# A change to a kernel

A Trainium2 kernel in raw Bass. Each change is traced through the code before it is run; then its result is given, and at the end why.

## The inputs

From the reference program:

~~~python
D_MODEL = 1024
BATCH = 1
SEQ = 256
DEPTH = 2
HEAD_DIM = 64
NSA_HEADS = 8
NSA_KV_HEADS = 2
NSA_GROUP = NSA_HEADS // NSA_KV_HEADS
MOBA_HEADS = 8
MIX_WIDTH = (NSA_HEADS + MOBA_HEADS) * HEAD_DIM
ROT_DIM = HEAD_DIM // 4
ROPE_THETA = 500000.0
CMP_LEN = 32
CMP_STRIDE = 16
CMP_HIDDEN = 256
SLC_BLOCK = 64
SLC_TOPN = 16
WINDOW = 512
MOBA_BLOCK = 256
MOBA_TOPK = 3
Q_BLOCK = 128
SLC_CHUNK = 128
MOBA_CHUNK = 32
D_FF = 2816
EPS = 1e-6
NEG = -1e30
FORCE_BONUS = 1e4
NSA_Q_COLS = NSA_HEADS * HEAD_DIM
NSA_KV_COLS = 3 * 2 * NSA_KV_HEADS * HEAD_DIM
NSA_GATE_COLS = NSA_HEADS * 3
MOBA_COLS = 3 * MOBA_HEADS * HEAD_DIM
IN_COLS = NSA_Q_COLS + NSA_KV_COLS + NSA_GATE_COLS + MOBA_COLS
RW_HEADS = 8
RW_HEAD_DIM = 64
RW_WIDTH = RW_HEADS * RW_HEAD_DIM
RW_DECAY_RANK = 64
RW_ICLR_RANK = 64
RW_GATE_RANK = 128
RW_COLS = 3 * RW_WIDTH + RW_DECAY_RANK + RW_ICLR_RANK + RW_GATE_RANK
RW_GN_EPS = 64e-5
RET_HEADS = 4
RET_QK_DIM = 64
RET_V_DIM = 128
RET_CHUNK = 128
def setup_inputs(seed=0):
    out = dict(first_inputs(seed))
    for name, value in second_inputs(seed + 1).items():
        if name != "x":
            out[name + "_2"] = value
    return out
def setup_inputs(seed=0):
    import zlib
    import numpy as np
    out = dict(_drawn_inputs(seed))
    spreads = {}
    factors = {'norm_ffn1': 3.579,
     'norm_mix': 4.318,
     'pos_ck': 8.0,
     'norm_ffn2': 4.128,
     'rw_w_up_2': 8.0,
     'rw_a0_2': 6.018,
     'rw_k_k_2': 4.867,
     'rw_k_a_2': 4.236,
     'rw_lnx_g_2': 5.402,
     'rw_lnx_b_2': 8.0,
     'sg_ln_g_2': 6.443,
     'sg_ln_b_2': 23.897,
     'ffn_conv_b_2': 4.942,
     'sg_b_2': 3.03}
    for name, (base, spread) in spreads.items():
        noise = np.random.default_rng([zlib.crc32(name.encode()), seed]).standard_normal(out[name].shape)
        drawn = base * np.exp(spread * noise) if base else spread * noise
        out[name] = __import__('jax').numpy.asarray(drawn.astype(out[name].dtype))
    for name, factor in factors.items():
        out[name] = (out[name] * factor).astype(out[name].dtype)
    return out
~~~

## The kernel

This version passes the check below. Parts that the changes do not touch are left out, as marked.

~~~python
from collections import Counter
from contextlib import ExitStack
import concourse.bass as bass
import numpy as np
from concourse import mybir
F32 = mybir.dt.float32
ALU = mybir.AluOpType
ACT = mybir.ActivationFunctionType
AX = mybir.AxisListType.X
P = 128
D = 1024
KT = D // P
S = 256
NT = S // P
DEPTH = 2
D_FF = 2816
# ... lines 17 to 32 left out
FF_W = 2 * P
N_CHUNK = D_FF // FF_W
# ... lines 35 to 57 left out
    at, place = 0, {}
# ... lines 59 to 81 left out
def norm_scalar(act, c, ph, t, before=None, between=None):
    s, n0 = ph.s, ph.n0
    for half in range(2):
        n, cols = 2 * t + half, slice(half * D // 2, (half + 1) * D // 2)
        if before:
            before.x_ready(act, t, half)
# ... lines 88 to 137 left out
def turned_high_scalar(act, c, banks, ph, high, of=BLOCKS):
# ... lines 139 to 142 left out
def turned_low_vector(dve, c, banks, ph, high, low, of=BLOCKS):
# ... lines 144 to 147 left out
NORM_COUNTS = dict(sumsq_ready=4, sum_ready=2, root_ready=2, rstd_ready=2, h_ready=4, turned=4, hT_high=4, hT_ready=4)
class Phase:
    prev = nxt = start = final = tables = None
# ... lines 151 to 172 left out
class FfnMemory:
    def __init__(self, at, name, place):
        part = KT * FF_W
        def block(kind, col):
            return at(f"{name}_{kind}_{col}", col, [P, part], F32R if "split" in kind else F32)[:]
        self.hT = at(f"{name}_hT_split", place["hT"], [P, 2, KT, S], F32R)
        self.act = at(f"{name}_act_split", place["act"], [P, 2, 2, 2, S], F32R)
        self.arrived = [[block(f"arrived_gate_up{slot}", col) for col in cols] for slot, cols in enumerate(place["arrived"])]
        self.arrived_down = block("arrived_down", place["arrived_down"])
        self.parts = [[[block(f"split_gate_up{slot}", col) for col in cols] for cols in place["parts"][slot]] for slot in range(2)]
        self.down_parts = [[block("split_down", col) for col in cols] for cols in place["down_parts"]]
        if "taps" in place:
            self.taps = at(f"{name}_taps", place["taps"], [P, 2, CONV_W])
def blocks(first, *shape):
    width = KT * FF_W
    if not shape:
        return first
    step = width * int(np.prod(shape[1:]))
    return [blocks(first + n * step, *shape[1:]) for n in range(shape[0])]
def ffn_phase(nc, c, phase, mem, gain, weights, factor=0.5, conv=None, turn_banks=FIRST_BANKS, row_banks=(4, 5), same_as=None):
    ph = Phase(nc, phase, "gain_loaded gate0 gate1 up0 up1 down gate_high gu_high gu_split "
                          "down_high down_split hidden_ready silu_ready product_ready act_high act_ready down_done "
# ... lines 195 to 197 left out
    hT_parts, act_parts = mem.hT, mem.act
# ... lines 199 to 202 left out
    hT = (hT_parts[:, 0], hT_parts[:, 1])
# ... lines 204 to 211 left out
    LOOPS = (N_CHUNK - LOOP0) // 2
    LAST = N_CHUNK - 1
    assert LOOP0 + 2 * LOOPS == N_CHUNK
    def tap(slot, which, f, j):
        at = (which * 2 + f) * 4 + j
        return taps[:, slot, at:at + 1]
    def arrived(part, slot):
        return mem.arrived_down if part == 2 else mem.arrived[slot][part]
    def flat(a):
        return a.rearrange("p k n -> p (k n)")
    def load_gate(sp):
        if ph.prev:
            ph.prev.free_first(sp)
        sp.dma_start(arrived(0, 0), weights[0:P, :]).then_inc(s["gate0"], 16)
    def sync(sp):
        def load_gu(i, slot, reuse):
            if reuse:
                sp.wait_ge(s["gu_split"], n0["gu_split"] + i * 2 - 2)
            for part in range(2):
                sp.dma_start(arrived(part, slot), weights[bass.ds(i * (3 * P) + part * P, P), :]
                             ).then_inc(s[gu_loaded[part][slot]], 16)
        def load_down(i, slot, reuse):
            if reuse:
                sp.wait_ge(s["down_split"], n0["down_split"] + i)
            sp.dma_start(arrived(2, slot), weights[bass.ds(i * (3 * P) + 2 * P, P), :]).then_inc(s["down"], 16)
# ... lines 237 to 249 left out
        sp.dma_start(arrived(1, 0), weights[P:2 * P, :]).then_inc(s["up0"], 16)
# ... lines 251 to 273 left out
    def scalar(act):
        def high_part(i, slot, n_loads, reuse, part):
# ... lines 276 to 278 left out
            act.activation(flat(w[part][slot][0]), arrived(part, slot), ACT.Copy).then_inc(s["gu_high"], 1)
# ... lines 280 to 282 left out
        def high_down(i, slot, reuse):
# ... lines 284 to 286 left out
            act.activation(flat(w[2][slot][0]), arrived(2, slot), ACT.Copy).then_inc(s["down_high"], 1)
        def high_first(part, h):
            act.wait_ge(s[gu_loaded[part][0]], n0[gu_loaded[part][0]] + 16)
            ks = slice(4 * h, 4 * h + 4)
            value = arrived(part, 0).rearrange("p (k n) -> p k n", k=KT)[:, ks]
# ... lines 292 to 295 left out
        def turned_high(of=BLOCKS):
            turned_high_scalar(act, c, turn_banks, ph, hT[0], of)
# ... lines 298 to 356 left out
        last_load = 16 * (N_CHUNK // 2)
# ... lines 358 to 367 left out
    def low_part(dve, i, slot, part):
        dve.wait_ge(s["gu_high"], n0["gu_high"] + i * 2 + part - 1)
        high, low = w[part][slot]
        dve.tensor_tensor(flat(low), arrived(part, slot), plain(flat(high)), ALU.subtract).then_inc(s["gu_split"], 1)
    def low_up(dve, q):
# ... lines 373 to 375 left out
        value = arrived(1, 0).rearrange("p (k n) -> p k n", k=KT)[:, ks]
        dve.tensor_tensor(low[:, ks], value, plain(high[:, ks]), ALU.subtract).then_inc(s["gu_split" if q == 3 else "up_split"], 1)
    def turned_low(dve, of):
        turned_low_vector(dve, c, turn_banks, ph, hT[0], hT[1], of)
    def low_gate(dve, h):
# ... lines 381 to 383 left out
        value = arrived(0, 0).rearrange("p (k n) -> p k n", k=KT)[:, ks]
        dve.tensor_tensor(low[:, ks], value, plain(high[:, ks]), ALU.subtract).then_inc(s["gu_split" if h else "gate_low"], 1)
# ... lines 386 to 398 left out
    def vector(dve):
# ... lines 400 to 402 left out
        def low_down(i, slot):
            dve.wait_ge(s["down_high"], n0["down_high"] + i + 1)
            high, low = w[2][slot]
            dve.tensor_tensor(flat(low), arrived(2, slot), plain(flat(high)), ALU.subtract).then_inc(s["down_split"], 1)
# ... lines 407 to 481 left out
    def tensor(pe):
        def rows(t, part, ks):
            toks = slice(t * P, (t + 1) * P)
            high, low = w[part][0]
            for k in ks:
                if part == 0 and k % 4 == 0:
                    pe.wait_ge(s["hT_ready"], n0["hT_ready"] + 2 * t + k // 4 + 1)
                last = matmul3(pe, c.ps[row_banks[t]][:, part * S:(part + 1) * S], (hT[0][:, k, toks], hT[1][:, k, toks]),
# ... lines 490 to 500 left out
        def hidden_by_rows():
            pe.wait_ge(s["gate_low"], n0["gate_low"] + 1)
            rows(0, 0, range(0, 4))
            pe.wait_ge(s["gu_split"], n0["gu_split"] + 1)
# ... lines 505 to 509 left out
            pe.wait_ge(s["gu_split"], n0["gu_split"] + 2)
# ... lines 511 to 520 left out
        def hidden(i, slot, after_first=None):
            for f in range(2):
                bank = c.ps[2 * slot + f]
                for part in range(2):
                    if after_first and f == 0 and part == 1:
                        after_first()
                    pe.wait_ge(s["gu_split"], n0["gu_split"] + i * 2 + part + 1)
                    high, low = w[part][slot]
                    for k in range(KT):
                        last = matmul3(pe, bank[:, part * S:(part + 1) * S],
                                       (high[:, k, f * P:(f + 1) * P], low[:, k, f * P:(f + 1) * P]),
                                       (hT[0][:, k, :], hT[1][:, k, :]), k == 0, k == KT - 1)
# ... lines 533 to 537 left out
        def down(i, slot, first=False):
            pe.wait_ge(s["down_split"], n0["down_split"] + i + 1)
# ... lines 540 to 553 left out
            hidden(i * 2 + LOOP0 + 1, 0)
            down(i * 2 + LOOP0, 1)
        hidden(LAST - 1, 1)
        down(LAST - 2, 0)
        hidden(LAST, 0)
        pe.wait_ge(s["down_split"], n0["down_split"] + LAST)
        pe.wait_ge(s["act_ready"], n0["act_ready"] + 2 * LAST)
        for t in range(NT if conv is not None else 1):
            for half in range(2):
                for f in range(2):
                    down_bank(1, f, t, half, False, False)
        pe.wait_ge(s["down_split"], n0["down_split"] + N_CHUNK)
        pe.wait_ge(s["act_ready"], n0["act_ready"] + 2 * N_CHUNK)
        for half in range(2):
            down_bank(0, 0, 0, half, False, False)
            down_bank(0, 1, 0, half, False, True).then_inc(s["bank_done"], 1)
        for half in range(2):
            if half and ph.nxt:
                ph.nxt.turn_first(pe)
            for f in range(2 if conv is None else 0):
                down_bank(1, f, 1, half, False, False)
            if half and ph.nxt:
                ph.nxt.turn_early(pe)
            down_bank(0, 0, 1, half, False, False)
            down_bank(0, 1, 1, half, False, True).then_inc(s["bank_done"], 1)
    def free_gain(sp):
        sp.wait_ge(s["h_ready"], n0["h_ready"] + 2 * NT)
    def free_first(sp):
        sp.wait_ge(s["gu_split"], n0["gu_split"] + 2 * N_CHUNK)
    def free_down(sp):
        sp.wait_ge(s["down_split"], n0["down_split"] + N_CHUNK)
    def free_parts(act):
        act.wait_ge(s["hidden_ready"], n0["hidden_ready"] + 2 * N_CHUNK)
    even, odd = 16 * (N_CHUNK - N_CHUNK // 2), 16 * (N_CHUNK // 2)
    ph.counts = Counter(gain_loaded=16, gate0=even, up0=even, gate1=odd, up1=odd, down=16 * N_CHUNK, gu_split=2 * N_CHUNK, gu_high=2 * N_CHUNK - 2,
                        gate_high=2, gate_low=1, up_high=2, up_split=3, rows_ready=2, rows_copied=2,
                        down_high=N_CHUNK, down_split=N_CHUNK, down_done=N_CHUNK - 2, bank_done=2 * NT, residual_done=2 * NT,
                        **{name: 2 * N_CHUNK for name in "hidden_ready silu_ready product_ready act_high act_ready".split()},
                        **NORM_COUNTS)
    ph.free_gain, ph.free_first, ph.free_second, ph.free_down, ph.free_parts = free_gain, free_first, free_first, free_down, free_parts
    ph.sync, ph.scalar, ph.vector, ph.tensor = sync, scalar, vector, tensor
    ph.vector_split, ph.vector_norm = vector_split, vector_norm
    ph.turn_early, ph.vector_between, ph.load_gate = turn_early, vector_between, load_gate
    return ph
RING = 3
UNIT = KT * 2 * P
class Ring:
    def __init__(self, ph, used, use_counts, arrived, parts):
        self.arrived, self.parts = arrived, parts
        self.s, self.n0, self.used, self.use_counts = ph.s, ph.n0, used, use_counts
    def load(self, sp, n, src):
        if n >= RING:
            sp.wait_ge(self.s["unit_split"], self.n0["unit_split"] + n - RING + 1)
        width = src.shape[1]
        sp.dma_start(self.arrived[n % RING][:, 0:width], src).then_inc(self.s[f"unit{n % RING}"], 16)
    def high(self, eng, n, width=UNIT, part=None):
        eng.wait_ge(self.s[f"unit{n % RING}"], self.n0[f"unit{n % RING}"] + 16 * (n // RING + 1))
        if n >= RING:
            eng.wait_ge(self.s[self.used], self.n0[self.used] + self.use_counts[n - RING])
        cols = slice(0, width) if part is None else slice(part * width // 4, (part + 1) * width // 4)
        eng.activation(self.parts[n % RING][0][:, cols], self.arrived[n % RING][:, cols], ACT.Copy
                       ).then_inc(self.s["unit_high"], 4 if part is None else 1)
    def low(self, eng, n, width=UNIT, part=None):
        slot = n % RING
        cols = slice(0, width) if part is None else slice(part * width // 4, (part + 1) * width // 4)
        eng.wait_ge(self.s["unit_high"], self.n0["unit_high"] + 4 * n + (4 if part is None else part + 1))
        last = eng.tensor_tensor(self.parts[slot][1][:, cols], self.arrived[slot][:, cols],
                                 plain(self.parts[slot][0][:, cols]), ALU.subtract)
        if part in (None, 3):
            last.then_inc(self.s["unit_split"], 1)
    def operand(self, n, first, width):
        return tuple(self.parts[n % RING][lo][:, first:first + width] for lo in range(2))
RING_NAMES = " unit0 unit1 unit2 unit_high unit_split"
def both(parts, *index):
    return tuple(parts[(slice(None), lo, *index)] for lo in range(2))
FIRST_BASE = 45568
N_JOBS = 20
JOBS_FIRST = 10
N_WORK = 3 * NT * 4 * NH + 3 * NT * P + NT * NH
W_UNIT = KT * (2 * P + GATE_COLS)
# ... lines 634 to 640 stand in the diff
    c.attention = at("attention", 4128, [P, 10 * S + N_WORK])
    c.branch_rows = at("branch_rows", 4128 + 10 * S + N_WORK, [P, 3, Q_COLS])
    c.wc2 = at("w_cmp2", 12320, [P, 2, 2, 2, DH])
    c.pos = at("pos", 43632 + W_UNIT, [P, 2, CJ])
    c.raw = at("raw", 12832, [P, N_TURNED, S])
    c.rot = at("rot", 17440, [P, N_ROT, S])
    c.vtok = at("v_tokens", 21024, [P, NT, 2 * P + Q_COLS])
    c.gates = at("gates", 22560, [P, NT, GATE_COLS])
    c.kc = at("k_cmp", 22608, [P, GROUPS, 16])
    c.vc = at("v_cmp_by_head", 22640, [P, NH, DH])
    widths = (UNIT, W_UNIT, UNIT)
    c.units_arrived = [at(f"mixer_arrived{n}", col, [P, w]) for n, (col, w) in enumerate(zip((23152, 43632, 25200), widths))]
    c.units_parts = [[at(f"mixer_parts{n}_{lo}", col + lo * w, [P, w], F32R)[:] for lo in range(2)] for n, (col, w) in enumerate(zip((27248, 35440, 31344), widths))]
    c.roots = at("roots", 40064, [P, S])[:]
    c.cos_rooted = at("cos_rooted", 40320, [P, S])[:]
    c.sin_rooted = at("sin_rooted", 40576, [P, S])[:]
    c.score_scale = at("score_scale", 40832, [P, NT])[:]
    c.spread = c.h[:, 1, 0:NT * P].rearrange("p (t n) -> p t n", t=NT)
    c.cos_part = c.work[:, 0:2 * S].rearrange("p (a n) -> p a n", a=2)
    c.kcols = c.h[:].rearrange("p t d -> p (t d)")[:, 0:2 * GROUPS * CJ * N_CMP].rearrange(
        "p (v j g n) -> p v j g n", v=2, g=GROUPS, j=CJ)
    hid_w = 2 * 2 * GROUPS * 16
    c.hid = c.work[:, 2 * S:2 * S + hid_w].rearrange("p (v f g n) -> p v f g n", v=2, f=2, g=GROUPS)
    c.hid_rows = c.work[:, D - P:D]
    c.hid_v = c.work[:, 2 * S + hid_w:2 * S + hid_w + 2 * NH * 16].rearrange("p (f g r n) -> p f g r n", f=2, g=GROUPS, r=REP)
Q_T, KS_T, KW_T, MQ_T, MK_T = 0, 4, 5, 6, 10
N_ROT = 14
CMP_T = N_ROT
N_TURNED = N_ROT + 4
W_IN = 2 * P + 4 * P + 2 * P + 2 * P + GATE_COLS + 3 * Q_COLS
WI_UNITS = [(n * 2 * P, 2 * P) for n in range(4)] + [(8 * P, 2 * P + GATE_COLS)]
WI_UNITS += [(10 * P + GATE_COLS + n * 2 * P, 2 * P) for n in range(6)]
def w_in_columns():
    def head(first, n):
        return list(range(first + n * DH, first + (n + 1) * DH))
    def kv(which):
        return Q_COLS + which * GROUPS * DH
    order = []
    for which in (0, 1):
        for g in range(GROUPS):
            order += head(kv(which), g)
    for j in range(REP):
        order += head(0, j) + head(0, REP + j)
    for which in (2, 4, 3, 5):
        order += head(kv(which), 0) + head(kv(which), 1)
    order += range(kv(6), IN_COLS)
    assert len(order) == W_IN
    return order
def attention_units():
    units = []
    for t in range(NT):
        units += [(t, b, r + g * REP) for b in (1, 2) for r in range(REP) for g in range(GROUPS)]
    return units + [(t, 3, h) for t in range(NT) for h in range(NH)]
NSA_COUNTS = dict(gain_loaded=16, unit0=80, unit1=80, unit2=80, pos_loaded=32, wc1_loaded=32, wc2_loaded=64,
                  hid_turned=1, hid_copied=1, pad_ready=2, unit_high=60, copied=20, gelu_ready=1, exp_ready=48, pT_ready=48, cmp_exp=1,
                  oT_high=4, unit_split=15, kcols_ready=1, sin_done=14, rotated=14, repeated=1, masked=48,
                  kv_copied=2, cmp_masked=1, cmp_max_ready=1, cmp_shifted=1, cmp_kept=1, cmp_sum_ready=1,
                  norm_step=25, cmp_pT_ready=1, branch_read=6, nsa_done=2, oT_ready=4, nsa_added=2, moba_done=2,
                  residual_done=4, projected=21, swapped=14, hid_ready=1, scored=48, kv_ready=1, p_turned=48,
                  cmp_scored=4, added=48, cmp_turned=1, cmp_summed=2, o_turned=4, nsa_out=2, out_ready=4,
                  roots_turned=1, scaled=2,
                  **{**NORM_COUNTS, "sum_ready": 1, "root_ready": 1, "rstd_ready": 2})
def nsa_phase(nc, c, gain, w_in, pos, w_c1, w_c2, w_out, same_as=None):
    ph = Phase(nc, "nsa",
                                "gain_loaded pos_loaded wc1_loaded wc2_loaded projected copied swapped sin_done rotated "
                                "kcols_ready pad_ready hid_ready gelu_ready repeated kv_ready kv_copied cmp_scored cmp_masked "
                                "cmp_max_ready cmp_shifted cmp_exp cmp_kept cmp_sum_ready cmp_turned cmp_pT_ready cmp_summed "
                                "hid_turned hid_copied scored masked exp_ready p_turned pT_ready added norm_step branch_read nsa_done moba_done o_turned "
                                "roots_turned scaled oT_high oT_ready nsa_out nsa_added out_ready residual_done" + NORM_NAMES + RING_NAMES, same_as)
    s, n0 = ph.s, ph.n0
    jobs = [(0, v * P, "both_ways", CMP_T + 2 * v) for v in range(2)]
    jobs += [(1 + j // 2, j % 2 * P, "rotate", Q_T + j) for j in range(4)]
    jobs += [(3, 0, "rotate", KS_T), (3, P, "rotate", KW_T), (4, 0, "tokens", 0), (4, 0, "tokens", 1)]
    jobs += [(5 + j // 2, j % 2 * P, "rotate", MQ_T + j) for j in range(8)]
    jobs += [(9 + half, 0, "values", 1 + half) for half in range(2)]
    N_IN = len(WI_UNITS)
    N_UNITS = N_IN + KT // 2
    assert len(jobs) == N_JOBS
    last_job = [max(i for i, job in enumerate(jobs) if job[0] == u) for u in range(N_IN)]
    ring = Ring(ph, "projected", [last + 1 for last in last_job] + [N_JOBS + 1], c.units_arrived, c.units_parts)
    rotated_jobs = [i for i, j in enumerate(jobs) if j[2] == "rotate"]
    at = 0
    def scratch(n):
        nonlocal at
        at += n
        return c.attention[:, at - n:at]
    units = attention_units()
    N_ATT = len(units)
    LAG = 3
    scores = [scratch(S) for _ in range(3)]
    BATCH = 4
    N_PLACES = 6
    probs = [scratch(S) for _ in range(4)] + [c.raw[:, n, :] for n in (KS_T, KW_T)]
    probsT = [scratch(S) for _ in range(3)] + [c.raw[:, CMP_T + n, :] for n in range(3)]
    low = scratch(NT * 4 * NH)
    total = scratch(NT * 4 * NH)
    weight = scratch(NT * 4 * NH)
    cs, cp, cpT = scratch(NT * P), scratch(NT * P), scratch(NT * P)
    c_low = scratch(NT * NH)
    parts = [c.branch_rows[:, b] for b in range(3)]
    o = c.h
    hid_bank = kv_bank = c.ps[4]
    ROOT_BANK = c.ps[5]
    KV_K, KV_V, CMP_S = 128, 192, 256
    NSA_T = 2 * NH
    MOBA = NT * NSA_T
    def n_done(t, b):
        return t * NSA_T + b * NH if b < 3 else MOBA + (t + 1) * NH
    def column(t, b, h):
        return (t * 4 + b) * NH + h
    def operands(t, b, h):
        if b == 3:
            rows = slice((h % 2) * DH, (h % 2 + 1) * DH)
            return rows, MQ_T + h // 2, MK_T + h // 2, 2 * P + h * DH
        g = h // REP
        return slice(g * DH, (g + 1) * DH), Q_T + h % REP, (KS_T, KW_T)[b - 1], (b - 1) * P + g * DH
    def job_bank(i):
        return c.ps[i % 4 if i < JOBS_FIRST else 0]
    def sum_bank(t, b):
        return c.ps[4 + b] if b < 3 else c.ps[4 + t]
    def score_place(u):
        return c.ps[1 + u % 2 * 2][:, 0:(units[u][0] + 1) * P]
    def turned_place(u):
        return c.ps[7][:, u % 2 * S:u % 2 * S + (units[u][0] + 1) * P]
    def out_bank(t, k, half):
        return c.ps[(4, 1)[half] if t == 0 and k >= 4 else (0, 2)[half]]
    def o_bank(n):
        return c.ps[(2, 6, 6, 6)[n]]
    def o_part(n):
        return n % 2, slice(n // 2 * 4, n // 2 * 4 + 4)
    N_PIECES = 24
    def job_of_piece(p):
        return (JOBS_FIRST + p // 2, p % 2 == 1) if p < 16 else (N_JOBS - 2 + (p - 16) // 4, p % 4 == 3)
    def width(n):
        return KT * WI_UNITS[n][1] if n < N_IN else 2 * D
    PIECE_AT = {u: p for p, u in enumerate(u for u in range(MOBA) if u % 4 != 3)}
    ENDS_AT = {u: job_of_piece(p)[0] for u, p in PIECE_AT.items() if job_of_piece(p)[1]}
    TURN_AT = {u + 1: job for u, job in ENDS_AT.items() if job < N_JOBS - 2}
    O_TURN = {31: 0, 40: 1, 47: 2}
    READ_AT = {12: (0, 1), 17: (0, 0), 20: (0, 2), 28: (1, 1), 30: (1, 0), 36: (1, 2)}
    BRANCH_ORDER = list(READ_AT.values())
    SUM_AT = {22: 0, 38: 1}
    OUT_STEPS = {34 + n: (0, n % 4, n // 4) for n in range(8)} | {44 + n: (1, n // 2, n % 2) for n in range(8)}
    SPLIT_AT = {u + q: (jobs[job][0] + RING, q) for u, job in ENDS_AT.items() if job == last_job[jobs[job][0]] for q in range(4)}
    SPLIT_AT |= {q: (jobs[JOBS_FIRST - 1][0] + RING, q) for q in range(4)}
    SPLIT_AT |= {47 + q: (N_UNITS - 1, q) for q in range(4)}
    N_STEPS = N_ATT + LAG + 1
    def sync(sp):
        prev, before = ph.prev.s, ph.prev.n0
        ph.prev.free_gain(sp)
        load_gain(sp, c, gain, s["gain_loaded"])
        at = 0
        sp.wait_ge(prev["gu_split"], before["gu_split"] + 2 * N_CHUNK - 2)
        for n in range(N_IN):
            ring.load(sp, n, w_in[:, at:at + width(n)])
            at += width(n)
            if n == RING - 1:
# ... lines 798 to 804 stand in the diff
                        sp.dma_start(c.wc2[:, kv, :, u], w_c2[kv].rearrange("(j p) n -> p j n", p=P)).then_inc(s["wc2_loaded"], 16)
            if n == RING:
                sp.wait_ge(prev["bank_done"], before["bank_done"] + 2 * NT)
                sp.dma_start(c.wc1[:, 0], w_c1[0].rearrange("(j p) n -> p j n", p=P)).then_inc(s["wc1_loaded"], 16)
        for n in range(N_IN, N_UNITS):
            ring.load(sp, n, w_out[(n - N_IN) * P:(n - N_IN + 1) * P, :])
    def gpsimd(pool):
        pool.wait_ge(ph.prev.s["act_ready"], ph.prev.n0["act_ready"] + 2 * N_CHUNK)
        pool.memset(c.hid, 0.0).then_inc(s["pad_ready"], 1)
        pool.memset(c.kc[:], 0.0).then_inc(s["pad_ready"], 1)
    def scalar(act):
        def copy_job(i):
            unit, _, kind, to = jobs[i]
            bank = job_bank(i)
            act.wait_ge(s["projected"], n0["projected"] + i + 1)
            if kind == "rotate":
                last = act.activation(c.raw[:, to, :], bank[:, 0:S], ACT.Copy)
            elif kind == "both_ways":
                act.wait_ge(s["scaled"], n0["scaled"] + i + 1)
                for g in range(GROUPS):
                    rows = slice(g * DH, (g + 1) * DH)
                    act.activation(c.raw[0:DH, to + g, :], c.raw[rows, MQ_T + i, :], ACT.Copy)
                    last = act.activation(c.raw[DH:P, to + g, 0:S - 1], c.raw[rows, MQ_T + i, 1:S], ACT.Copy)
            elif kind == "tokens":
                root = c.stat[:, 4 + to:5 + to]
                act.activation(c.gates[:, to], bank[:, 2 * P:2 * P + GATE_COLS], ACT.Sigmoid, scale=root)
                last = act.activation(c.vtok[:, to, 0:2 * P], bank[:, 0:2 * P], ACT.Copy, scale=root)
            else:
                for t in range(NT):
                    last = act.activation(c.vtok[:, t, to * S:(to + 1) * S], bank[:, t * S:(t + 1) * S], ACT.Copy,
                                          scale=c.stat[:, 4 + t:5 + t])
            last.then_inc(s["copied"], 1)
        def high_after(i):
            unit = jobs[i][0]
            if i == last_job[unit]:
                ring.high(act, unit + RING, width(unit + RING))
        def exponent(u):
            keys = (units[u][0] + 1) * P
            col = column(*units[u])
            act.wait_ge(s["masked"], n0["masked"] + u + 1)
            if u >= N_PLACES:
                act.wait_ge(s["p_turned"], n0["p_turned"] + u - N_PLACES + 1)
            act.activation(probs[u % N_PLACES][:, 0:keys], scores[u % 3][:, 0:keys], ACT.Exp, scale=-1.0,
                           bias=low[:, col:col + 1], accum_out=total[:, col:col + 1]).then_inc(s["exp_ready"], 1)
        def copy_probs(u):
            keys = (units[u][0] + 1) * P
            act.wait_ge(s["p_turned"], n0["p_turned"] + u // 2 * 2 + 2)
            if u >= N_PLACES:
                act.wait_ge(s["added"], n0["added"] + u - N_PLACES + 1)
            act.activation(probsT[u % N_PLACES][:, 0:keys], turned_place(u), ACT.Copy).then_inc(s["pT_ready"], 1)
        def o_high(n):
            t, ks = o_part(n)
            act.wait_ge(s["o_turned"], n0["o_turned"] + n + 1)
            act.wait_ge(s["projected"], n0["projected"] + N_JOBS)
            act.activation(c.hT_parts[:, 0, ks, t * P:(t + 1) * P], o_bank(n)[:].rearrange("p (k n) -> p k n", k=4),
                           ACT.Copy).then_inc(s["oT_high"], 1)
        def squares(t, half):
            n, cols = 2 * t + half, slice(half * D // 2, (half + 1) * D // 2)
            ph.prev.x_ready(act, t, half)
            act.activation(c.raw[:, 2 * n:2 * n + 2, :].rearrange("p a n -> p (a n)"), c.x[:, t, cols], ACT.Square,
                           accum_out=c.stat[:, n:n + 1]).then_inc(s["sumsq_ready"], 1)
        def first_high(*of):
            turned_high_scalar(act, c, FIRST_BANKS, ph, c.hT_parts[:, 0], of)
        ring.high(act, 0, width(0))
        root_table(act, c)
        squares(0, 0)
        squares(0, 1)
        first_high(0, 1)
        squares(1, 0)
        first_high(2)
        squares(1, 1)
        first_high(3)
        ring.high(act, 1, width(1))
        act.wait_ge(s["sum_ready"], n0["sum_ready"] + 1)
        act.activation(c.stat[:, 6:8], c.stat[:, 4:6], ACT.Sqrt, bias=c.eps, scale=1.0 / D).then_inc(s["root_ready"], 1)
        ring.high(act, 2, width(2))
        act.wait_ge(s["rstd_ready"], n0["rstd_ready"] + 1)
        act.wait_ge(s["projected"], n0["projected"] + 2)
        high_after(1)
        for i in range(JOBS_FIRST):
# ... lines 885 to 1364 left out
        self.of = {key: self.sb[:, at:at + n] for key, (at, n) in place.items()}
# ... lines 1366 to 1419 left out
def first_block(nc, c, c2, a, start, tables2, out):
    def ffn(l, name, same_as=None, **banks):
        return ffn_phase(nc, c, "ffn", c.ffn, a[f"norm_{name}"][l], a[name][l], same_as=same_as, **banks)
# ... lines 1423 to 1425 left out
    def follow(before, ph):
        before.nxt, ph.prev = ph, before
    first_map(nc, c)
    ffn1 = ffn(0, "ffn1")
# ... lines 1430 to 1432 left out
    ffn2 = ffn(0, "ffn2", ffn1, turn_banks=(3, 7, 5, 6), row_banks=(4, 7))
    follow(ffn1, nsa1)
    follow(nsa1, ffn2)
    ffn3 = ffn(1, "ffn1", ffn2)
    follow(ffn2, ffn3)
    nsa2 = nsa(1, nsa1)
    ffn4 = ffn(1, "ffn2", ffn3, turn_banks=(3, 7, 5, 6), row_banks=(4, 7))
# ... lines 1440 to 1496 left out
def final_norm_phase(nc, c, name, gain, out):
# ... lines 1498 to 1500 left out
    def sync(sp):
        sp.wait_ge(ph.prev.s["act_ready"], ph.prev.n0["act_ready"] + 2 * N_CHUNK)
# ... lines 1503 to 1559 left out
             for part in range(2) for i in range(DH // 4)]
RET_PARTNER = list(range(DH // 4, DH // 2)) + list(range(DH // 4))
PROJECT_COLS = [RET_OFF + 512, 512, 768, 1536, 0, 256, 1024, 1280, RET_OFF, RET_OFF + 256]
PROJECT_COLS += [RET_OFF + 768] + [SG_OFF + 512, SG_OFF + 768] + [RET_OFF + 1024, RET_OFF + 1280] + [SG_OFF, SG_OFF + 256]
CONV_W = 16
def second_constants():
    c = {}
    half = DH // 2
    inv = (1.0 / (np.float32(10000.0) ** np.linspace(0.0, 1.0, half, dtype=np.float32))).astype(np.float32)
    ang = np.arange(S, dtype=np.float32)[:, None] * inv[None, :]
    cos, sin = np.ones((P, S), np.float32), np.zeros((P, S), np.float32)
    for row, d in enumerate(RET_ORDER[:P]):
        i, sign = d % half, 1 if d % DH >= half else -1
        cos[row], sin[row] = np.cos(ang[:, i]), sign * np.sin(ang[:, i])
    c["ret_cos"], c["ret_sin"] = cos, sin
    gamma = 1.0 - 2.0 ** (-5.0 - np.arange(RET_H))
    j, i = np.arange(P)[:, None], np.arange(S)[None, :]
    for h in range(RET_H):
        first = np.where(i >= j, gamma[h] ** np.maximum(i - j, 0), 0)
        c[f"ret_decay{h}"] = np.concatenate([first, first[:, :P]], 1).astype(np.float32)
    s, t = np.arange(P)[:, None], np.arange(P)[None, :]
    before, until = (s < t).astype(np.float32), (s <= t).astype(np.float32)
    c["rw_mask"] = np.concatenate([before, until, before, until], 1)
    s, t = np.arange(P)[:, None] % DH, np.arange(DH)[None, :]
    c["below"] = (s > t).astype(np.float32)
    c["eye"] = (s == t).astype(np.float32)
    c["level0_t"] = ((s // 2 == t // 2) & (s % 2 < t % 2)).astype(np.float32)
    for level in range(1, LEVELS - 1):
        b = 2**level
        low = (s // (2 * b) == t // (2 * b)) & (s % (2 * b) >= b) & (t % (2 * b) < b)
        c[f"level{level}"] = low.astype(np.float32)
    s, t = np.arange(P)[:, None], np.arange(P)[None, :]
    c["same_head"] = (s // DH == t // DH).astype(np.float32)
    c["head_pair"] = (s // DH == np.arange(2)[None, :]).astype(np.float32)
    c["rw_eps"] = np.full((P, 1), 64e-5, np.float32)
    c["ones"] = np.ones((P, P), np.float32)
    return c
SECOND_BASE = 58112
def second_map(nc, c):
    def at(name, col, shape, dtype=F32):
        return nc.alloc_sbuf_tensor_at(name, shape, dtype, offset=SECOND_BASE + 4 * col)
    c.hT_parts = at("normed_T_parts", 9344, [P, 2, KT, S], F32R)
    c.vecs = at("vectors", 4096, [P, 40])
    c.mu, c.w0, c.a0, c.k_k, c.k_a, c.r_k = (c.vecs[:, a:b] for a, b in
                                             ((0, 14), (14, 18), (18, 22), (22, 26), (26, 30), (30, 34)))
    c.low_rank = at("low_rank", 4136, [P, 2 * RW_W])
    c.vt = at("rw_v_tokens", 5160, [P, NT, RW_W])
    c.ret_rot = at("ret_rot", 6184, [P, 4, S])
    c.ret_v = at("ret_v", 7208, [P, NT, RET_H * RET_V])
    c.ret_g = at("ret_g", 8232, [P, NT, RET_H * RET_V])
    c.st = at("row_stats", 9256, [P, 64])
    kept = at("rw_kept", 0, [P, 4, PAIRS * S])
    c.gt = at("rw_g_tokens", 13440, [P, NT, RW_W])
    c.bonus = at("rw_bonus", 14464, [P, NT, NH])
    c.rw_small = at("rw_small", 9320, [P, 3, PAIRS, NT])
    LOCAL = 14480
    local = at("rw_local", LOCAL, [P, 8, PAIRS * S])
    c.rw = [local[:, n] for n in range(6)] + [kept[:, n] for n in range(4)] + [local[:, n] for n in (6, 7)]
    c.kr = kept[:, 2:4].rearrange("p a n -> p (a n)").rearrange("p (j c n) -> p j c n", j=PAIRS, c=NT)
    c.ret_raw = at("ret_raw", LOCAL + 8192, [P, 4, S])
    c.thin = at("thin", LOCAL + 9224, [P, 2, S])
    c.units_arrived = [at(f"rw_project_arrived{n}", col, [P, UNIT])[:] for n, col in enumerate((36656, 38704, 40752))]
    c.units_parts = [[at(f"rw_project_parts{n}_{lo}", col, [P, UNIT], F32R)[:] for lo, col in enumerate(cols)]
                     for n, cols in enumerate(((24272, 26320), (28368, 34512), (30416, 32464)))]
    c.first_arrived = [at(f"first_project_arrived{n}", col, [P, UNIT])[:] for n, col in enumerate((28368, 40752, 36560))]
    c.first_parts = [[at(f"first_project_parts{n}_{lo}", col, [P, UNIT], F32R)[:] for lo, col in enumerate(cols)]
                     for n, cols in enumerate(((24272, 26320), (38608, 34512), (30416, 32464)))]
    c.pairs_of = at("pairs", LOCAL, [P, UNITS, 3 * P])[:]
    c.z_t = at("inverse_T", LOCAL + 6144, [P, UNITS, P])[:]
    c.inner = at("inner", LOCAL + 8192, [P, 2, 512])
    c.rhs0 = at("rw_rhs", LOCAL + 9216, [P, RW_W])
    c.sg_ws = c.inner[:, 0].rearrange("p (g n) -> p g n", g=4)
    c.sg_squares = c.inner[:, 1]
    c.sg_wsT = c.work[:, 0:RW_W].rearrange("p (g n) -> p g n", g=4)
    c.sg_ln = c.low_rank[:].rearrange("p (a n) -> p a n", a=2)
    c.z = at("inverse", 37584, [P, UNITS, P])[:]
    c.low = at("level_rows", 39632, [P, 2, 512])
    c.a_rows = at("a_rows", 34512, [P, UNITS, P])[:]
    c.y_parts = at("branches_T", 26320, [P, 2, 2, 4, S], F32R)
    c.half_arrived = [at(f"mix_arrived{n}", col, [P, HALF_UNIT])[:] for n, col in enumerate((40752, 41776, 36560))]
# ... lines 1640 to 1646 stand in the diff
class HalfUnits:
    NAMES = "half0 half1 half2 half_high half_split used"
    def __init__(self, c, s, layer):
        self.arrived, self.parts, self.s, self.layer = c.half_arrived, c.half_parts, s, layer
    def loads_of(self, n):
        in_layer = len(range(n % RING, N_HALF_UNITS, RING))
        return 16 * (self.layer * in_layer + n // RING + 1)
    def split_of(self, n):
        return self.layer * N_HALF_UNITS + n + 1
    def used_of(self, n):
        return self.layer * (N_HALF_UNITS - RING) + n + 1
    def load(self, sp, n, src):
        if n >= RING:
            sp.wait_ge(self.s["half_split"], self.split_of(n - RING))
        sp.dma_start(self.arrived[n % RING], src).then_inc(self.s[f"half{n % RING}"], 16)
    def high(self, act, n):
        act.wait_ge(self.s[f"half{n % RING}"], self.loads_of(n))
        if n >= RING:
            act.wait_ge(self.s["used"], self.used_of(n - RING))
        act.activation(self.parts[n % RING][:, 0], self.arrived[n % RING], ACT.Copy).then_inc(self.s["half_high"], 1)
    def low(self, dve, n):
        dve.wait_ge(self.s["half_high"], self.split_of(n))
        high, low = both(self.parts[n % RING])
        dve.tensor_tensor(low, self.arrived[n % RING], plain(high), ALU.subtract).then_inc(self.s["half_split"], 1)
    def operand(self, n, first, width):
        return tuple(self.parts[n % RING][:, lo, first:first + width] for lo in range(2))
def rw_project_phase(nc, c, gain, w_in, vecs, w_up, a_up, g_up, halves, mix_w, spatial, arrived, parts, half_after):
    ph = Phase(nc, "rw_project", "gain_loaded vecs_loaded low_loaded "
                               "projected copied keep_ready mixed "
                               "thin_ready small_ready z_ready kk_ready heads_summed norm_ready "
                               "swapped rotated v_turned rk_ready bonus_ready g_ready "
                               "dve_step centred exps_ready ws_loaded ln_loaded ws_turned "
                               "sg_summed sg_mean sg_squared sg_rooted" + NORM_NAMES + RING_NAMES)
    s = ph.s
    jobs = [(0, 0, "ret_v", 0)]
    jobs += [(1 + n // 2, n % 2 * P, "rw", to) for n, to in enumerate(
        [(K_, j) for j in range(4)] + [("thin", j) for j in range(2)] + [(which, j) for which in (R_, V_) for j in range(4)])]
    jobs += [(8 + j // 2, j % 2 * P, "ret", j) for j in range(4)]
    jobs += [(10 + n, 0, kind, (n + 1) % 2) for n, kind in enumerate("ret_v sg_v sg_v ret_g ret_g sg_u sg_u".split())]
    bank_of = [5, 0, 1, 6, 7, 4, 5, 0, 1, 0, 1, 4, 5, 0, 1, 4, 5, 0, 1] + [(5, 0, 1)[n % 3] for n in range(len(jobs) - 19)]
    RET = 15
    LATE = RET + 4
    LOAD_SPATIAL = 14
    N_UNITS = len(PROJECT_COLS)
    last_job = [max(i for i, job in enumerate(jobs) if job[0] == u) for u in range(N_UNITS)]
    ring = Ring(ph, "projected", [last + 1 for last in last_job], arrived, parts)
    mu_of = {K_: 4, R_: 0, V_: 8, "thin": 12}
    N_RW = 14
    rw = c.rw
    rw3 = [a.rearrange("p (j n) -> p j n", j=PAIRS) for a in rw]
    rw4 = [a.rearrange("p (j c n) -> p j c n", j=PAIRS, c=NT) for a in rw]
    kr = c.kr.rearrange("p j c (x n) -> p j c x n", x=2)
    sg = c.h[:].rearrange("p t (x n) -> p t x n", x=2)
    own = c.st[:, 0:N_RW]
    def mixed_place(to):
        which, j = to
        return c.thin[:, j, :] if which == "thin" else rw3[which][:, j]
    def mix_column(to):
        m = mu_of[to[0]] + to[1]
        return slice(m, m + 1)
    def sync(sp):
        prev, before = ph.prev.s, ph.prev.n0
        ph.prev.free_gain(sp)
        load_gain(sp, c, gain, s["gain_loaded"])
        sp.wait_ge(prev["hidden_ready"], before["hidden_ready"] + 2 * N_CHUNK - 2)
        for n in range(N_UNITS):
            ring.load(sp, n, w_in[n * P:(n + 1) * P, :])
            if n == 1:
                sp.wait_ge(prev["down_split"], before["down_split"] + N_CHUNK)
                sp.wait_ge(prev["act_ready"], before["act_ready"] + 2 * N_CHUNK)
                sp.dma_start(c.vecs[:, 0:34], vecs).then_inc(s["vecs_loaded"], 16)
                if ph.final:
                    ph.final.load(sp)
                    ph.tables.load(sp)
                sp.wait_ge(prev["bank_done"], before["bank_done"] + 2 * NT)
            if n == 2:
                sp.dma_start(c.low_rank[0:DH, 0:RW_W], w_up).then_inc(s["low_loaded"], 16)
                sp.dma_start(c.low_rank[DH:P, 0:RW_W], a_up).then_inc(s["low_loaded"], 16)
                sp.dma_start(c.low_rank[:, RW_W:], g_up).then_inc(s["low_loaded"], 16)
            if n == LOAD_SPATIAL:
# ... lines 1727 to 1739 left out
    def scalar(act):
        act.wait_ge(ph.prev.s["gu_split"], ph.prev.n0["gu_split"] + 2 * N_CHUNK)
# ... lines 1742 to 1970 left out
    def tensor(pe):
# ... lines 1972 to 1988 left out
        def project(lo, hi):
            for i in range(lo, hi):
# ... lines 1991 to 1995 left out
                before = max([j for j in range(i) if bank_of[j] == bank_of[i]], default=None)
                if before is not None:
                    if jobs[before][2] == "rw":
                        pe.wait_ge(s["mixed"], before)
                    else:
                        pe.wait_ge(s["copied"], before + 1)
# ... lines 2002 to 2111 left out
    order = [("gate", 0, 1), ("gate", 0, 2), ("gate", 1, 1), ("gate", 1, 2)]
# ... lines 2113 to 2840 left out
def second_block(nc, c, a, out, halves, rw_project):
    for l in range(DEPTH):
        scan_mix = scan_mix_phase(nc, c, a["rw_lnx_g_2"][l].rearrange("h d -> (h d)"),
                                  a["rw_lnx_b_2"][l].rearrange("h d -> (h d)"), halves[l], a["mix_w"][l])
        conv_ffn = ffn_phase(nc, c, "conv_ffn", c.conv_ffn, a["norm2_g_2"][l], a["conv_ffn"][l], 1.0, a["conv"][l])
        last = l + 1 == DEPTH
        project = final_norm_phase(nc, c, "final", a["final_g_2"], out) if last else rw_project(l + 1)
        scan_mix.nxt, conv_ffn.prev = conv_ffn, scan_mix
        conv_ffn.nxt, project.prev = project, conv_ffn
        with nc.Block() as block:
            @block.sync
            def _(sp):
                scan_mix.sync(sp)
                conv_ffn.sync(sp)
# ... lines 2855 to 2859 left out
            def _(act):
                scan_mix.scalar(act)
                conv_ffn.scalar(act)
                project.scalar(act)
            @block.vector
            def _(dve):
                scan_mix.vector(dve)
                conv_ffn.vector(dve)
# ... lines 2868 to 2870 left out
            def _(pe):
                scan_mix.tensor(pe)
                conv_ffn.tensor(pe)
                if not last:
                    project.tensor(pe)
        end_phases(nc, scan_mix, conv_ffn, project)
def chunked(gate, up, down):
    gate, up = (x.reshape(DEPTH, KT, P, N_CHUNK, 1, FF_W).transpose(0, 3, 4, 2, 1, 5).reshape(DEPTH, N_CHUNK, 1, P, -1)
                for x in (gate, up))
    down = down.reshape(DEPTH, N_CHUNK, 1, FF_W // P, P, D).transpose(0, 1, 2, 4, 3, 5).reshape(DEPTH, N_CHUNK, 1, P, -1)
    return np.concatenate([gate, up, down], 2).reshape(DEPTH, N_CHUNK * 3 * P, -1)
def by_partition(w):
    return w.reshape(DEPTH, KT, P, -1).transpose(0, 2, 1, 3).reshape(DEPTH, P, -1)
def laid_out(a):
# ... lines 2885 to 2914 left out
    a["conv"] = conv.reshape(DEPTH, 4, 2, N_CHUNK, 2, P).transpose(0, 3, 5, 2, 4, 1).reshape(DEPTH, N_CHUNK * P, CONV_W)
    for name in ("ffn1", "ffn2"):
        a[name] = chunked(*(a.pop(f"w_{name}_{part}") for part in ("gate", "up", "down")))
    up = a.pop("ffn_w_up_2")
    a["conv_ffn"] = chunked(up[:, :, :D_FF], up[:, :, D_FF:], a.pop("ffn_w_down_2"))
# ... lines 2920 to 2932 left out
~~~

## The check

Each version is built for the chip and then run in the instruction-level simulator with its race detector on. The run must end, and the outputs must be finite and agree with the reference within bounds. A version can fail by a data race, a semaphore race, a deadlock, NaN or inf, wrong values, a read of memory that it has not written, or a refusal by the build. The simulator fills memory that was never written with NaN and refuses most reads of bytes that still belong to an earlier tile. The race detector takes semaphore waits and drains, with what follows from them, as order. Queue order serves between TensorE's matmuls and transposes, except in the row-tile case below; on another engine it does not order a compute instruction's write after an earlier compute instruction's read, whatever the distance. It also counts as data races, when nothing orders them, two engines on one PSUM bank and 32-partition quadrant, reads included; two matmuls from different row tiles of one tiling mode into one bank and quadrant; and two Pool instructions in which different Q7 cores both read or both write the same 16 partitions, the cores being counted from each operand's start partition. A wait on an engine's compute instruction covers its earlier compute instructions. Most reads of SBUF or PSUM bytes last written under another tensor's name are refused, padding included.

## Change 1, to the kernel above

~~~diff
--- before.py
+++ after.py
@@ -634,7 +634,7 @@
 def first_map(nc, c):
     def at(name, col, shape, dtype=F32):
         return nc.alloc_sbuf_tensor_at(name, shape, dtype, offset=FIRST_BASE + 4 * col)
-    c.ffn = FfnMemory(at, "ffn", dict(hT=32, act=4128, arrived_down=6176, arrived=(blocks(9200, 2), blocks(23152, 2)),
+    c.ffn = FfnMemory(at, "ffn", dict(hT=32, act=4144, arrived_down=6304, arrived=(blocks(9200, 2), blocks(23152, 2)),
                                       parts=(blocks(13296, 2, 2), blocks(27248, 2, 2)), down_parts=blocks(35440, 2, 2)))
     c.hT_parts = at("mixer_T_parts", 32, [P, 2, KT, S], F32R)
     c.wc1 = at("w_cmp1", 4128, [P, 2, CJ, CMP_HID])
@@ -798,7 +798,7 @@
                 for kv in range(2):
                     sp.dma_start(c.pos[:, kv, :], pos[kv].rearrange("(j u) d -> (u d) j", u=2),
                                  allow_slow_non_contiguous=True).then_inc(s["pos_loaded"], 16)
-                sp.wait_ge(prev["gu_split"], before["gu_split"] + 2 * N_CHUNK)
+                sp.wait_ge(prev["down_split"], before["down_split"] + N_CHUNK)
                 sp.dma_start(c.wc1[:, 1], w_c1[1].rearrange("(j p) n -> p j n", p=P)).then_inc(s["wc1_loaded"], 16)
                 for kv in range(2):
                     for u in range(2):
@@ -1640,7 +1640,7 @@
     c.half_parts = [at(f"mix_parts{n}", col, [P, 2, HALF_UNIT], F32R) for n, col in enumerate((30416, 32464, 24272))]
     c.y_rw_parts = at("rw_T_parts", 7208, [P, 2, 4, S], F32R)
     c.merged_parts = at("merged_parts", LOCAL, [P, 2, KT, S], F32R)
-    c.conv_ffn = FfnMemory(at, "conv_ffn", dict(hT=18656, act=30432, arrived=(blocks(8240, 2), blocks(26320, 2)), arrived_down=12368,
+    c.conv_ffn = FfnMemory(at, "conv_ffn", dict(hT=18656, act=30448, arrived=(blocks(8240, 2), blocks(26320, 2)), arrived_down=12368,
                                                 parts=(blocks(48, 2, 2), ((36656, 38704), (24240, 40752))),
                                                 down_parts=((14512, 16560), (32560, 34608)), taps=22752))
 R_, K_, V_, A_, LW, KK, BH, KH, KR, KR2, E1, E2 = range(12)
~~~

### Trace

1. Hunks.
 - Hunk 1: `c.ffn` `act` moves from column 4128 to 4144, and `arrived_down` from 6176 to 6304, under FIRST_BASE.
 - Hunk 2: in `nsa_phase.sync`, the wait before the DMA to `c.wc1[:, 1]` and the `c.wc2` DMAs changes from `gu_split` at +22 to `down_split` at +11.
 - Hunk 3: `c.conv_ffn` `act` moves from 30432 to 30448 under SECOND_BASE.

2. First map inside the FFN. `hT` is 2·8·256 = 4096 words, 32..4128. `act` is 2048 words, now 4144..6192. `arrived_down` is 8·256 = 2048 words, now 6304..8352. `arrived` slot 0 starts at 9200. Nothing overlaps, and offsets remain multiples of four bytes.

3. Against the mixer loads. `w_cmp1` is 2·16·256 = 8192 words at 4128..12320 (CJ = 32·64/128 = 16). Half 0 is 4128..8224 and half 1 is 8224..12320. `arrived_down` used to end exactly at 8224; it now covers 8224..8352 of half 1. Does the DMA to half 1 overtake the last read of `arrived_down`? Vector's `low_down` reads it and increments `down_split`, once per chunk, 11 in all. The new `down_split` wait at +11 therefore needs the last of these. Scalar's read increments `down_high`, which `low_down` awaits at `i + 1`, so it is covered too. The last load was waited for before those reads.

4. What did the dropped `gu_split` wait protect? Half 1 and `w_cmp2` (12320..12832) lie over gate slot 0 (9200..11248) and up slot 0 (11248..13296). Chunk 10 uses slot 0, `hidden(LAST, 0)`. Its reads are Scalar's high copies and Vector's `low_part` subtracts. If the last `low_down` follows the last `low_part` on Vector, a wait on the former covers the latter, and `low_part` waits on `gu_high`, covering Scalar. The main Vector order is in left-out lines 407 to 481. Tensor consumes the chunk 10 gate and up operands before its final down wait, which agrees with that order but does not prove it. The printed lines show no contrary order.

5. Can the later wait hang? SP has by then issued units 0, 1 and 2 and `pos`; all FFN loads precede them. Unit 3 needs `unit_split` 1, from a load already issued. The last `down_split` needs the FFN down load and its high copy, neither from an NSA load after the wait. Soon after, SP waits for `bank_done` +4, which itself requires Tensor's `down_split` +11. No cycle appears. Half 0, 4128..8224, also overlaps `act` and is behind `bank_done`, the final matmuls reading it.

6. NSA back to ffn2. Scratch: scores 4128..4896, probs to 5920, probsT to 6688, then small buffers to 7664; branch rows are 7664..8176, 8176..8688, 8688..9200. Old `arrived_down` reached branch row 1 up to 8224; the new one reaches 8352, so no additional branch is touched. `act` now touches 16 words of probsT[1], 6176..6192. Tensor read those earlier in its queue, and FFN activation output depends on `hidden_ready`, a later Tensor result. The NSA `free_down` body is left out. The down load formerly covered probsT[1] and probsT[2], the statistics and rows 0 and 1, so its affected tensor set has not grown.

7. First map to second map. The bases differ by 12544 bytes, 3136 columns. `vectors` is first-map 7232..7272, `low_rank` 7272..8296, `rw_v_tokens` 8296..9320. New `arrived_down` adds a 56-word overlap with `rw_v_tokens`. Is a token write early enough to race? The tokens derive from projected V jobs; Tensor passes `down_split` +11 in the old FFN before those projections. Their consumers inherit that order. `vectors` and `low_rank` loads come after the explicit `down_split` +11 wait at n == 1. The kept arrays touched by `act` remain 0, 1 and 2 (3136..6208).

8. Second map. New `act` is 30448..32496. Slot 1 arrived ends 26320 + 4096 = 30416; `down_parts` begins 32560. Do new neighbours collide? `half_parts` occupy 30416..32464 and 32464..34512, both overlapped already. The project parts have the same boundary. `branches_T` ends at 30416. The 16-word move adds no tensor. Writes and reads use the moved name throughout; no padding read appears.

9. The riskiest new access is the half 1 DMA over 8224..8352. It is closed by `sp.wait_ge(prev["down_split"], before["down_split"] + N_CHUNK)`. The residual doubt is the unprinted Vector order for the last gate/up split. The forecast is a pass.

Verdict before the run: it passes the check (chance of passing: 88 in 100).

### Result

The version passed the check. It also gave the right result on a Trainium2 chip.

## Why change 1 passed

A near version failed with a data race:

~~~text
RaceCondition: Single-core race (core 0)
WRITE(w_cmp1_72) without proper synchronization with prior op WRITE(ffn_arrived_down_6304_58) that updates ffn_down to 176, but this WRITE only waited on ffn_down >= 160. Both are SDMA packets (numbered per (queue, engine) ring, over the whole run, in the order their producers registered them): prior is packets on HWDGE queue of SP (qSPDynamicHW) engines 0,1,2,3,4,5,6,7,8,9,10,11,12,13,14,15 (#37 on engine 0); current is packets on HWDGE queue of SP (qSPDynamicHW) engines 0,1,2,3,4,5,6,7,8,9,10,11,12,13,14,15 (#44 on engine 0): same ring (engine 0), but no packet from #37 up to (not including) [cut]
[cut]
~~~

From that version to this one:

~~~diff
--- before.py
+++ after.py
@@ -799,5 +799,5 @@
                     sp.dma_start(c.pos[:, kv, :], pos[kv].rearrange("(j u) d -> (u d) j", u=2),
                                  allow_slow_non_contiguous=True).then_inc(s["pos_loaded"], 16)
-                sp.wait_ge(prev["gu_split"], before["gu_split"] + 2 * N_CHUNK)
+                sp.wait_ge(prev["down_split"], before["down_split"] + N_CHUNK)
                 sp.dma_start(c.wc1[:, 1], w_c1[1].rearrange("(j p) n -> p j n", p=P)).then_inc(s["wc1_loaded"], 16)
                 for kv in range(2):
~~~

The easiest break is the DMA to `c.wc1[:, 1]`. `w_cmp1` starts at column 4128, so this half covers 8224..12320. `arrived_down` moved to 6304..8352 and now shares 128 columns with it; from 6176 it ended exactly at 8224.

`sp.wait_ge(prev["down_split"], before["down_split"] + N_CHUNK)` keeps it right. `low_down` reads `arrived(2, slot)` after `down_high` reaches `i + 1`, then increments `down_split`. The eleventh increment therefore follows the last load and both of its reads.

The near version waited for `gu_split` at +22, which says nothing of the last down load. Its message names that pair: the write of `w_cmp1_72` against the write of `ffn_arrived_down_6304_58` that takes `ffn_down` to 176 = 16·11, with only 160 = 16·10 waited for. Both ran on SP's HWDGE ring. The DMA page of the Trainium skill states that one queue does not order two DMAs' writes; a completion wait does. The message applies the same rule.

The dropped wait also guarded gate and up slot 0, 9200..13296, under the same DMAs. The Vector order that must cover them is left out; the simulator found no race.

The trace in hindsight. Step 3 decided it: it found 8224..8352 and tied the last `low_down` to the new wait. Step 4 rested on the left-out order of the last gate and up splits against the last down split; the simulator pass settles that its detector saw these accesses as ordered. Step 3's claim that the load was waited for rests on left-out lines of `high_down`, and the pass agrees with it. Step 6 noted the left-out NSA `free_down` body; no race was reported there. The chip's right result is a single observation and proves no order.

To carry over. When a buffer's address moves, recompute its end against later tensors laid over it, and check that each DMA into the new overlap waits on the semaphore of the moved buffer's last reader, or on one that itself requires it. When that wait replaces another, check what the old one guarded.
